# A change to a kernel

A Trainium2 kernel in Tile. Each change is traced through the code before it is run; then its result is given, and at the end why.

## The inputs

From the reference program:

~~~python
D_MODEL = 1024
BATCH = 1
SEQ = 2048
DEPTH = 1
HEAD_DIM = 64
N_HEADS = D_MODEL // HEAD_DIM
N_SB_HEADS = N_HEADS // 2
N_CA_HEADS = N_HEADS - N_SB_HEADS
D_SB = N_SB_HEADS * HEAD_DIM
D_CA = N_CA_HEADS * HEAD_DIM
D_IN = 3 * D_SB + 3 * D_CA
D_FF = 4 * D_MODEL
CHUNK = 64
LEFT_CHUNKS = 8
BAND = (LEFT_CHUNKS + 1) * CHUNK
REL_CLIP = 128
N_REL = 2 * REL_CLIP + 1
Q_BLOCK = 128
EPS = 1e-6
NEG_INF = -1e30
kernel_name = "hybrid_stickbreak_chunkrel_adaln_encoder"
_drawn_inputs = setup_inputs
def setup_inputs(seed: int = 0) -> dict:
    key = jax.random.key(seed)
    ks = jax.random.split(key, 16)
    f32 = jnp.float32
    x = jax.random.normal(ks[0], (BATCH, SEQ, D_MODEL), f32)
    c = jax.random.normal(ks[1], (BATCH, D_MODEL), f32)
    g_norm1 = 1.0 + 0.01 * jax.random.normal(ks[2], (DEPTH, D_MODEL), f32)
    w_in = jax.random.normal(ks[3], (DEPTH, D_MODEL, D_IN), f32) * D_MODEL ** -0.5
    g_q = 1.0 + 0.01 * jax.random.normal(ks[4], (DEPTH, HEAD_DIM), f32)
    g_k = 1.0 + 0.01 * jax.random.normal(ks[5], (DEPTH, HEAD_DIM), f32)
    rel_bias = 0.1 * jax.random.normal(ks[6], (DEPTH, N_CA_HEADS, N_REL), f32)
    w_o = jax.random.normal(ks[7], (DEPTH, D_MODEL, D_MODEL), f32) * D_MODEL ** -0.5
    g_norm2 = 1.0 + 0.01 * jax.random.normal(ks[8], (DEPTH, D_MODEL), f32)
    w1 = jax.random.normal(ks[9], (DEPTH, D_MODEL, D_FF), f32) * D_MODEL ** -0.5
    w2 = jax.random.normal(ks[10], (DEPTH, D_FF, D_MODEL), f32) * D_FF ** -0.5
    w_ada = jax.random.normal(ks[11], (DEPTH, D_MODEL, 6 * D_MODEL), f32) * (0.5 * D_MODEL ** -0.5)
    b_ada = 0.01 * jax.random.normal(ks[12], (DEPTH, 6 * D_MODEL), f32)
    return {"x": x, "c": c, "g_norm1": g_norm1, "w_in": w_in, "g_q": g_q, "g_k": g_k,
            "rel_bias": rel_bias, "w_o": w_o, "g_norm2": g_norm2, "w1": w1, "w2": w2,
            "w_ada": w_ada, "b_ada": b_ada}
def setup_inputs(seed=0):
    import zlib
    import numpy as np
    out = dict(_drawn_inputs(seed))
    spreads = {}
    factors = {'g_norm1': 8.0, 'g_q': 8.0, 'g_k': 8.0, 'rel_bias': 8.0, 'g_norm2': 8.0, 'b_ada': 3.443}
    for name, (base, spread) in spreads.items():
        noise = np.random.default_rng([zlib.crc32(name.encode()), seed]).standard_normal(out[name].shape)
        drawn = base * np.exp(spread * noise) if base else spread * noise
        out[name] = __import__('jax').numpy.asarray(drawn.astype(out[name].dtype))
    for name, factor in factors.items():
        out[name] = (out[name] * factor).astype(out[name].dtype)
    return out
~~~

## The kernel

This version passes the check below. Parts that the changes do not touch are left out, as marked.

~~~python
from contextlib import ExitStack
from itertools import product
import concourse.bass as bass
import concourse.tile as tile
from concourse import mybir
from concourse.masks import make_identity
from concourse._compat import with_exitstack
F32 = mybir.dt.float32
F32R = mybir.dt.float32r
BF16 = mybir.dt.bfloat16
AF = mybir.ActivationFunctionType
ALU = mybir.AluOpType
AX = mybir.AxisListType
PSUM = bass.MemoryType.PSUM
DRAM = bass.MemoryType.DRAM
P = 128
S = 2048
D = 1024
HD = 64
NH = 8
DFF = 4096
KT = D // P
TB = 512
NTB = S // TB
CW = 256
NEG = -1e30
EPS = 1e-6
class Ordered:
    def __init__(self, tc, eng):
        self.tc, self.eng = tc, eng
    def __getattr__(self, name):
        f = getattr(self.eng, name)
        return lambda *x, **y: self.tc.keep_in_program_order(f(*x, **y))
class Banks:
    def __init__(self, *homes):
        self.homes = list(homes)
    def tile(self, shape, dtype, tag, name):
        pl, tag, bufs = self.homes.pop(0)
        self.homes.append((pl, tag, bufs))
        return pl.tile(shape, dtype, tag=tag, name=name, bufs=bufs)
class Later:
    def __init__(self):
        self.jobs = []
    def add(self, ticks, job):
        self.jobs.append([ticks, job])
    def tick(self):
        for j in self.jobs:
            j[0] -= 1
        now = [j for j in self.jobs if j[0] <= 0]
        self.jobs = [j for j in self.jobs if j[0] > 0]
        for j in now:
            j[1]()
    def flush(self):
        while self.jobs:
            self.jobs.pop(0)[1]()
@with_exitstack
def encoder_kernel(ctx, tc, xT, c, g1, g2, w_in, w_rest, gqk, bias, w_o, w1, w2, w_ada, b_ada, out):
    nc = tc.nc
    act, dve, pool, sp = nc.scalar, nc.vector, nc.gpsimd, nc.sync
    pe = Ordered(tc, nc.tensor)
    osp = Ordered(tc, nc.sync)
    WIN = 640
    cpool = ctx.enter_context(tc.tile_pool(name="cpool", bufs=1))
    dram = ctx.enter_context(tc.tile_pool(name="dram", bufs=1, space=DRAM))
    rp = ctx.enter_context(tc.tile_pool(name="rp", bufs=2))
    rows = {}
    ring = ctx.enter_context(tc.tile_pool(name="ring", bufs=3))
    padr = ctx.enter_context(tc.tile_pool(name="padr", bufs=1, side="right"))
    padr.tile([P, 56], F32, tag="pad", name="padr")
    pz = ctx.enter_context(tc.tile_pool(name="pz", bufs=4, space=PSUM))
    zb, db = (pz, "z", 4), (pz, "ps", 2)
    dense = Banks(db)
    hx = ctx.enter_context(ExitStack())
    hxp = hx.enter_context(tc.tile_pool(name="hxp", bufs=KT))
    def scratch(name, shape, *counts):
        return {i: dram.tile(shape, F32, name=name + "_".join(map(str, i))) for i in product(*map(range, counts))}
    scr_q = scratch("scr_q", [P, 2, TB], 2, NTB, NH // 2)
    scr_k = scratch("scr_k", [2, P, TB], 2, NTB, NH // 2)
    scr_v = scratch("scr_v", [NH // 2, P, TB // P, 2 * HD], 2, NTB, 2)
    scr_m = scratch("scr_m", [P, 2, TB], NTB, KT)
    scr_x = scratch("scr_x", [P, TB], NTB, KT)
    scr_w = scratch("scr_w", [P, KT, 2, CW], 4)
    scr_wv = scratch("scr_wv", [P, KT, 2, TB], 2)
    scr_wo = scratch("scr_wo", [P, 2, KT, P], KT)
    scr_b = scratch("scr_b", [P, WIN], NH)
# ... lines 86 to 99 stand in the diff
    pool.memset(zero, 0.0)
    mhalf = cpool.tile([P, 2 * NH], F32, name="mhalf")
    pool.memset(mhalf, -0.5)
    gcol = cpool.tile([P, 2, KT], F32, name="gcol")
    gqk_sb = cpool.tile([P, 2], F32, name="gqk_sb")
    gqk_s = cpool.tile([P, 2], F32, name="gqk_s")
    bcol = cpool.tile([P, 6 * KT], F32, name="bcol")
    mod = cpool.tile([P, 6 * KT], F32, name="mod")
    aff = cpool.tile([P, 2, KT], F32, name="aff")
    cols = cpool.tile([P, 184], F32, name="cols")
    pool.memset(cols, 0.0)
    small = {t: [cols[:, 8 * (4 * i + j) : 8 * (4 * i + j) + 1] for j in range(4)] for i, t in enumerate(("m0", "m1", "l", "r"))}
    def column(tag):
        small[tag].append(small[tag].pop(0))
        return small[tag][-1]
    later = Later()
    def split(hi, lo, src, lo_eng=None):
        act.copy(hi, src)
        (lo_eng or dve).tensor_tensor(lo, src, hi.bitcast(F32), op=ALU.subtract)
    def rsqrt(y, v, t):
        n = v.shape[-1]
        pool.tensor_tensor(y, v, mhalf[:, :n], op=ALU.pow)
        pool.tensor_tensor(t, y, y, op=ALU.mult)
        pool.tensor_tensor(t, t, v, op=ALU.mult)
        pool.tensor_scalar(t, t, -0.5, 1.5, op0=ALU.mult, op1=ALU.add)
        pool.tensor_tensor(y, y, t, op=ALU.mult)
    def norm_sums(pl, src, tg, eng=None):
        acc = pl.tile([P, TB], F32, tag="nsa", name=f"nsa{tg}")
        for k in range(KT):
            x = src(k)
            if k == 0:
                act.activation(acc, x, AF.Square)
                continue
            sq = pl.tile([P, TB], F32, tag="nsq", name=f"nsq{tg}_{k}")
            act.activation(sq, x, AF.Square)
            (eng or dve).tensor_tensor(acc, acc, sq, op=ALU.add)
        return acc
    def norm_columns(pp, acc, tg):
        pv = pp.tile([P, TB], F32, tag="ps", name=f"pv{tg}")
        for i in range(4):
            pe.matmul(pv[:, i : i + 1], acc[:, i * P : (i + 1) * P], ones[:, 0:1], start=True, stop=True)
        return pv
    def norm_powers(pl, pv, tg):
        v = pl.tile([P, 4], F32, tag="nv", name=f"nv{tg}")
        dve.tensor_scalar(v, pv[:, 0:4], 1.0 / D, EPS, op0=ALU.mult, op1=ALU.add)
        y = pl.tile([P, 4], F32, tag="ny", name=f"ny{tg}")
        t = pl.tile([P, 4], F32, tag="nt", name=f"nt{tg}")
        rsqrt(y, v, t)
        return y
    def norm_diagonal(pl, y, tg):
        dg = pl.tile([P, 4, P], F32, tag="ndg", name=f"ndg{tg}", bufs=1)
        dve.tensor_tensor(
            dg, ident.unsqueeze(1).to_broadcast([P, 4, P]), y.unsqueeze(2).to_broadcast([P, 4, P]), op=ALU.mult
        )
        return dg
    def norm_rstd(pl, pp, acc, tg, meanwhile=None):
        y = norm_powers(pl, norm_columns(pp, acc, tg), tg)
        if meanwhile:
            meanwhile()
        return norm_diagonal(pl, y, tg)
    def norm_spread(pp, dg, tg):
        pr = pp.tile([P, TB], F32, tag="ps", name=f"pr{tg}")
        for i in range(4):
            pe.matmul(pr[:, i * P : (i + 1) * P], ones, dg[:, i, :], start=True, stop=True)
        return pr
    def norm_apply(which, x, k, dst, pl, tg):
        j = 3 * which * KT + k
        a, b = aff[:, which, k : k + 1], mod[:, j : j + 1]
        hi, lo = dst[k][:, 0, :], dst[k][:, 1, :]
        act.activation(x, x, AF.Identity, scale=a, bias=b)
        split(hi, lo, x)
    def mm3(ps, st_hi, st_lo, mv_hi, mv_lo, first, last, more=False):
        pe.matmul(ps, st_hi, mv_hi, start=first, stop=False, skip_group_check=more)
        pe.matmul(ps, st_hi, mv_lo, start=False, stop=False, skip_group_check=more)
        pe.matmul(ps, st_lo, mv_hi, start=False, stop=last, skip_group_check=more)
    def store_qk(kind, ca, ps, st, pair, tb, g=None):
        if g is None:
            split(st[:, 0, :], st[:, 1, :], ps)
        else:
            act.activation(st[:, 0, :], ps, AF.Copy, scale=g)
            dve.scalar_tensor_tensor(st[:, 1, :], ps, g, st[:, 0, :].bitcast(F32), op0=ALU.mult, op1=ALU.subtract)
        at = (ca, tb, pair)
        sp.dma_start(scr_k[at].rearrange("l d t -> d l t") if kind else scr_q[at], st.bitcast(F32))
    stores, drain = [], []
    def residual(g, n, ps, xr):
        dve.scalar_tensor_tensor(xr, ps, mod[:, 2 * KT + n : 2 * KT + n + 1], xr, op0=ALU.mult, op1=ALU.add)
        stores.append(lambda: sp.dma_start(scr_x[g, n], xr))
# ... lines 187 to 192 left out
    pa, er = ctx.enter_context(ExitStack()), ctx.enter_context(ExitStack())
    if True:
        xp = er.enter_context(tc.tile_pool(name="xp", bufs=KT + 2, side="right"))
        adaw = er.enter_context(tc.tile_pool(name="adaw", bufs=4, side="right"))
        hp = er.enter_context(tc.tile_pool(name="hp", bufs=1, side="right"))
        np_ = pa.enter_context(tc.tile_pool(name="np_", bufs=2))
        padn = pa.enter_context(tc.tile_pool(name="padn", bufs=1))
        padn.tile([P, 32], F32, tag="pad", name="padn")
        stp = pa.enter_context(tc.tile_pool(name="stp", bufs=6))
        wp = pa.enter_context(tc.tile_pool(name="wp", bufs=WT))
        ppc = er.enter_context(tc.tile_pool(name="ppC", bufs=1, space=PSUM))
# ... lines 204 to 234 left out
        def weight_parts(key, m):
            f, p = key
            w = w_tile(f"{f}_{p}_{m}")
            wts.setdefault(key, []).append(w)
# ... lines 239 to 265 left out
        def project(key, tb, ht, last):
# ... lines 267 to 287 left out
            for tt in range(4):
                ps = pp.tile([P, TB], F32, tag="ps", name=f"pt{nm}_{tt}")
# ... lines 290 to 298 left out
                if kind == 2:
                    if tt % 2 == 0:
                        svs = [
                            stp.tile([P, NH // 2, 2, 2, HD], F32R, tag="st", name=f"sv{nm}_{tt}_{hf}") for hf in range(2)
                        ]
                    for hf, sv in enumerate(svs):
                        half = ps[:, hf * CW : (hf + 1) * CW].rearrange("p (h d) -> p h d", d=HD)
# ... lines 306 to 316 left out
                dve.tensor_reduce(v, sq.rearrange("p (h d) -> p h d", d=HD), axis=AX.X, op=ALU.add)
                dve.tensor_scalar(v, v, 1.0 / HD, EPS, op0=ALU.mult, op1=ALU.add)
# ... lines 319 to 321 left out
                def scale(tt=tt, ps=ps, y=y):
                    q = stp.tile([P, TB], F32, tag="qh", name=f"qh{nm}_{tt}", bufs=6)
                    qh.append(q)
                    dve.tensor_tensor(
                        q.rearrange("p (h d) -> p h d", d=HD), ps.rearrange("p (h d) -> p h d", d=HD),
                        y.unsqueeze(2).to_broadcast([P, NH, HD]), op=ALU.mult,
                    )
                scales.append([0, scale])
                if tt == 3:
                    def turn(n):
                        pt = pq.tile([P, TB], F32, tag="ps", name=f"px{nm}_{n}")
                        for i in range(4):
                            pe.transpose(pt[:, i * P : (i + 1) * P], qh[i][:, n * P : (n + 1) * P], ident)
                        store_qk(kind, 1, pt, stage(f"{nm}_{n}"), n, tb, gqk_s[:, kind : kind + 1])
# ... lines 336 to 347 left out
        def prepare_bias(h):
            b = stp.tile([P, WIN], F32, tag="bg", name=f"b{h}", bufs=2)
            sp.dma_start(b, bias[h])
            def rest():
                pool.memset(b[0:HD, WIN - HD :], NEG)
                pool.memset(b[HD:P, 0:HD], NEG)
# ... lines 354 to 365 left out
        def load_x(tb, q=None):
            xts[tb] = []
            for k in range(KT):
                xt = xp.tile([P, TB], F32, tag="xt", name=f"xt{tb}_{k}")
                (q or sp).dma_start(xt, xT[k * P : (k + 1) * P, tb * TB : (tb + 1) * TB])
                xts[tb].append(xt)
        def start_norm(tb, wait, more):
            tg = f"a{tb}"
            acc = norm_sums(np_, lambda k: xts[tb][k], tg)
            def second():
                dg = norm_rstd(np_, pq, acc, tg)
# ... lines 377 to 397 left out
        act.activation(cg[:, 0:1], zero, AF.Sigmoid)
# ... lines 399 to 404 left out
        def load_first(k):
            if k % 2 == 0:
                wraw.append(ring.tile([P, 2, 3, CW], F32, tag="r8", name=f"wf{k}"))
# ... lines 408 to 416 left out
        acc = norm_sums(np_, lambda k: xts[3][k], "a3")
# ... lines 418 to 420 left out
        dg = norm_rstd(np_, pq, acc, "a3", lambda: ada_column(KT, adas[KT]))
# ... lines 422 to 497 left out
                start_norm(1, 5, 3)
            if (job, n) == ((0, 10, 2), 0):
                norms.flush()
                end_norm(1, h_tile(1))
                load_x(0)
                behind.add(2, lambda: start_norm(0, 3, 2))
            if (job, n) == ((1, 6, 1), 2):
                norms.flush()
                end_norm(0, h_tile(0))
            if (job, n) == ((1, 6, 0), 1):
                sp.dma_start(scr_h, whole[0].bitcast(F32))
        def run_job(n):
            nonlocal credit
            key, t = jobs[n][:2], jobs[n][2]
            last = n + 1 == len(jobs) or jobs[n + 1][:2] != key
            load_raws()
            if last and key != keys[-1]:
                after = keys[keys.index(key) + 1]
                coming.extend((after, m) for m in range(len(wts.get(after, ())), count[after]))
            bank = project(key, t, hts[t], last)
            for b in range(2 if key[1] < 4 else 4):
                hook(jobs[n], b)
                next(bank)
                behind.tick()
                norms.tick()
                later.tick()
                credit += (2.4 if key[0] else 1.65) if key[1] > 3 else 1.0 * key[0]
                while todo and credit > 0:
                    cost, job = todo.pop(0)
                    job()
                    credit -= cost
            for _ in bank:
                pass
            assert not coming
        for n in range(len(jobs) - 1):
            run_job(n)
        for _, job in todo:
            job()
        todo.clear()
        behind.flush()
        affine(1)
    er.close()
    ph = ctx.enter_context(ExitStack())
    if True:
        kp0 = ph.enter_context(tc.tile_pool(name="kp0", bufs=3, side="right"))
        zp = ph.enter_context(tc.tile_pool(name="zp", bufs=6, side="right"))
        zw = ph.enter_context(tc.tile_pool(name="zw", bufs=12, side="right"))
        ppo = ctx.enter_context(tc.tile_pool(name="ppo", bufs=2, space=PSUM))
        ab = (ppo, "acc", 2)
        ldq = osp
        sp = nc.sync
        def load_q(ca, h, g):
            q = kp0.tile([P, 2, TB], F32R, tag="q", name=f"q{ca}_{h}_{g}")
            r = (h % 2) * HD
            for dup in range(2):
                ldq.dma_start(q[dup * HD : (dup + 1) * HD, :, :].bitcast(F32), scr_q[ca, g, h // 2][r : r + HD])
            return q
        def load_k(ca, h, tb, n, nm):
            k = (kp1 if ca else kp0).tile([P, n * TB], F32R, tag=f"k{ca}", name=f"k{ca}_{h}_{nm}")
            r = (h % 2) * HD
            for i in range(n):
                for l in range(2):
                    ldq.dma_start(
                        k[l * HD : (l + 1) * HD, i * TB : (i + 1) * TB].bitcast(F32),
                        scr_k[ca, tb + i, h // 2][l, r : r + HD],
                    )
            return k
        def load_v(ca, h, tb, n, nm):
            v = (kp1 if ca else kp0).tile([P, n * TB // P, 2 * HD], F32R, tag=f"v{ca}", name=f"v{ca}_{h}_{nm}", bufs=3 if ca == 0 else 2)
            for i in range(n):
                ldq.dma_start(
                    v[:, i * 4 : i * 4 + 4].bitcast(F32),
                    scr_v[ca, tb + i, h // 4][h % 4],
                )
            return v
        def finish(u):
            r = (u.h % 2) * HD
            q = HD - r
            if u.h % 2 == 0:
                pend["o"] = op.tile([P, TB], F32, tag="o", name=f"o{u.nm}")
# ... lines 578 to 586 stand in the diff
            q = act if u is units[-1] else sp
            q.dma_start(scr_m[u.g, u.ca * 4 + u.h // 2], os.bitcast(F32))
            if u.ca and u.h == NH - 1 and u.g > 0:
                filler.append(Filler(outproj, u.g))
        pend = {}
        class Unit:
            def __init__(self, h, g, first, last):
                self.h, self.g, self.first, self.last = h, g, first, last
                self.nm = f"{self.ca}_{h}_{g}"
                self.ws = []
                self.wt = {}
            def transposes(self, j):
                kb, q0, q1 = self.blocks[j]
                nm = f"{self.nm}_{kb}"
                wt = pz.tile([P, TB], F32, tag="z", name=f"wt{nm}")
                for qi in range(q0, q1):
                    pe.transpose(wt[:, qi * P : (qi + 1) * P], self.weights(qi, kb), ident)
                self.wt[j] = wt
            def parts(self, j):
                kb, q0, q1 = self.blocks[j]
                nm = f"{self.nm}_{kb}"
                wt = self.wt[j]
                wh = wtp.tile([P, TB], F32R, tag="wth", name=f"wth{nm}")
                wl = wtp.tile([P, TB], F32R, tag="wtl", name=f"wtl{nm}")
                cols = slice(q0 * P, q1 * P)
                split(wh[:, cols], wl[:, cols], wt[:, cols])
                self.wt[j] = (wh, wl, cols, kb)
            def values(self, j):
                if j == 0 and self.first:
                    pend["acc"] = ppo.tile([P, TB], F32, tag="acc", name=f"acc{self.nm}")
                self.acc = pend["acc"]
                wh, wl, cols, kb = self.wt.pop(j)
                end = self.last and j == len(self.blocks) - 1
                pe.matmul(self.acc[:, cols], self.v[:, kb, :], wh[:, cols], start=self.first and j == 0, stop=False)
                pe.matmul(self.acc[:, cols], self.v[:, kb, :], wl[:, cols], start=False, stop=end)
                if end:
                    soon.append(lambda: finish(self))
        class SB(Unit):
            ca = 0
            def __init__(self, h, g, c):
                self.c = c
                super().__init__(h, g, c == g, c == NTB - 1)
                self.nm += f"_{c}"
                self.diag = c == g
                self.weight = 0.7 if self.diag else 1.0
                self.blocks = [(kb, 0, kb + 1 if self.diag else 4) for kb in (3, 2, 1, 0)]
            def load(self):
                if self.first:
                    pend["q"] = load_q(0, self.h, self.g)
                    pend["last"] = [None] * 4
                self.q = pend["q"]
                self.carry = pend["last"]
                self.k = load_k(0, self.h, self.c, 1, f"{self.g}_{self.c}")
            def load_values(self):
                self.v = load_v(0, self.h, self.c, 1, f"{self.g}_{self.c}")
            def scores(self, qi):
                nm = f"{self.nm}_{qi}"
                c0 = qi * P if self.diag else 0
                n = TB - c0
# ... lines 646 to 654 stand in the diff
                n = TB - c0
                z = self.z
                b = zw.tile([P, TB], F32, tag="w", name=f"b{nm}")
# ... lines 658 to 667 stand in the diff
                self.carry[qi] = pt[:, n : n + 1]
                self.ws.append((b, c0))
            def soft2(self, qi):
                pass
            def weights(self, qi, kb):
                w, c0 = self.ws[qi]
                return w[:, kb * P - c0 : (kb + 1) * P - c0]
        class CA(Unit):
            ca = 1
            def __init__(self, h, g):
                super().__init__(h, g, True, True)
                self.weight = 0.9 * (1 if g < NTB - 1 else 0.75)
                self.nk = min(2 * TB, S - g * TB)
                order = [3] + [kb for kb in (4, 2, 1, 0, 5, 6, 7) if kb < self.nk // P]
                self.blocks = [(kb, max(0, kb - 4), min(4, kb + 1)) for kb in order]
            def load(self):
                h, g, nk = self.h, self.g, self.nk
                self.q = load_q(1, h, g)
                self.k = load_k(1, h, g, nk // TB, f"{g}")
                self.bt = op.tile([P, WIN], F32, tag="bias", name=f"bias{h}_{g}", bufs=2)
                n = min(WIN, nk)
                sp.dma_start(self.bt[:, :n], scr_b[h,][:, :n])
            def load_values(self):
                self.v = load_v(1, self.h, self.g, self.nk // TB, f"{self.g}")
            def size(self, qi):
                n = min(WIN, self.nk - qi * P)
                return n, min(n, TB)
            def scores(self, qi):
                nm = f"{self.nm}_{qi}"
                n, hn = self.size(qi)
                if qi == 0 and n > hn:
                    self.tails = pz.tile([P, TB], F32, tag="z", name=f"ct{nm}")
                    for i in range(STEPS):
                        t = self.tails[:, i * P : (i + 1) * P]
                        ks = slice(i * P + TB, i * P + WIN)
                        for l in range(2):
                            pe.matmul(t, self.q[:, l, i * P : (i + 1) * P], self.k[:, ks], start=l == 0, stop=l == 1)
                self.z = z = pz.tile([P, TB], F32, tag="z", name=f"cz{nm}")
                ks = slice(qi * P, qi * P + hn)
                for l in range(2):
                    pe.matmul(z[:, :hn], self.q[:, l, qi * P : (qi + 1) * P], self.k[:, ks], start=l == 0, stop=l == 1)
            def tail(self, qi):
                nm = f"{self.nm}_{qi}"
                n, hn = self.size(qi)
                s = zp.tile([P, WIN], F32, tag="p", name=f"s{nm}")
                m = 3e38
                if n > hn:
                    m = column("m0")
                    t = self.tails[:, qi * P : (qi + 1) * P]
                    dve.tensor_tensor_reduce(s[:, hn:n], t, self.bt[:, hn:n], -1.0, 3e38, ALU.add, ALU.min, m)
                self.sm[qi] = (s, m)
            def soft1(self, qi):
                nm = f"{self.nm}_{qi}"
                n, hn = self.size(qi)
                if qi == 0:
                    self.sm = {}
                    self.tail(0)
                self.s, m = self.sm.pop(qi)
                self.m = column("m1")
                dve.tensor_tensor_reduce(
                    self.s[:, :hn], self.z[:, :hn], self.bt[:, :hn], -1.0, m, ALU.add, ALU.min, self.m
                )
                if qi < STEPS - 1:
                    self.tail(qi + 1)
            def soft2(self, qi):
                nm = f"{self.nm}_{qi}"
                n = min(WIN, self.nk - qi * P)
                e = zw.tile([P, WIN], F32, tag="w", name=f"e{nm}")
                l = column("l")
                r = column("r")
                act.activation(e[:, :n], self.s[:, :n], AF.Exp, bias=self.m, scale=-1.0, accum_out=l)
                self.ws.append(e)
                def scale():
                    dve.reciprocal(r, l)
                    pool.tensor_tensor(e[:, :n], e[:, :n], r.to_broadcast([P, n]), op=ALU.mult)
                first.append(scale)
            def weights(self, qi, kb):
                return self.ws[qi][:, (kb - qi) * P : (kb - qi + 1) * P]
        RESTS = {"wait": 4, "start": 3}
        resident = {}
        svs = []
        turn = [0]
        class Filler:
# ... lines 751 to 754 left out
            def fetch(self, n):
                while len(self.tiles) < n:
                    pl = (hx2, hxp, hxp)[turn[0] % 3]
                    turn[0] += 1
                    for k in range(len(self.tiles), len(self.tiles) + KT // 2):
                        t = pl.tile([P, 2, TB], F32R, tag="hx", name=f"fx{turn[0]}_{k}")
                        sp.dma_start(t.bitcast(F32), self.src(k))
                        self.tiles.append(t)
# ... lines 763 to 766 left out
            def load(self):
                if self.loaders:
                    self.ws.append(self.loaders.pop(0)())
# ... lines 770 to 777 left out
        def fill_qkv(self, tb, ht, pieces):
# ... lines 779 to 808 left out
            for n, piece in enumerate(pieces):
# ... lines 810 to 814 left out
                for j in range(banks):
# ... lines 816 to 818 left out
                    for k in range(KT):
                        if j == banks - 1:
                            while coming and coming[0][0] <= k:
                                nxt.append(coming.pop(0)[1]())
# ... lines 823 to 831 left out
                    def keep():
                        if piece not in wide:
                            st = fp.tile([P, 2, TB], F32R, tag="st", name=f"st{nm}")
                            store_qk(piece // 2, 0, ps, st, piece % 2 * 2 + j, tb)
                        else:
                            if j % 2 == 0:
                                svs[:] = [
                                    fp.tile([P, NH // 2, 2, 2, HD], F32R, tag="st", name=f"sv{nm}_{hf}") for hf in range(2)
                                ]
                            for hf, sv in enumerate(svs):
                                half = ps[:, hf * CW : (hf + 1) * CW].rearrange("p (h d) -> p h d", d=HD)
                                split(sv[:, :, j % 2, 0, :], sv[:, :, j % 2, 1, :], half)
                                if j % 2:
                                    sp.dma_start(
                                        scr_v[piece // 6, tb, hf][:, :, j - 1 : j + 1, :].rearrange("h p t e -> p h (t e)"),
                                        sv.rearrange("p h t l d -> p h (t l d)").bitcast(F32),
                                    )
                        if j == banks - 1:
                            have.add((piece, tb))
                    yield keep
        def outproj(self, g):
# ... lines 853 to 862 left out
            for n in range(KT):
# ... lines 864 to 866 left out
                if n + 2 < KT:
                    ws.append(load(n + 2))
# ... lines 869 to 881 left out
        def finish_row(g, n, ps, xr):
# ... lines 883 to 888 left out
            def square():
                sq = rows[g] if n == 0 else op.tile([P, TB], F32, tag="otmp", name=f"sq{g}_{n}")
                act.activation(sq, xr, AF.Square)
                if n:
                    soon.append(lambda: add(sq))
            def add(sq):
                pool.tensor_tensor(rows[g], rows[g], sq, op=ALU.add)
                if n == KT - 1:
                    later.add(3, second)
            def second():
                pv = norm_columns(dense, rows[g], f"m{g}")
                def powers():
                    y = norm_powers(op, pv, f"m{g}")
                    later.add(2, lambda: spread(y))
                later.add(1, powers)
            def spread(y):
                dg = norm_diagonal(op, y, f"m{g}")
                later.add(2, lambda: third(dg))
            def third(dg):
                pr = dense.tile([P, TB], F32, tag="ps", name=f"prm{g}")
                for i in range(4):
                    pe.matmul(pr[:, i * P : (i + 1) * P], ones, dg[:, i, :], start=True, stop=True)
                later.add(1, lambda: dve.tensor_copy(rows[g], pr))
            if n == 0:
                rows[g] = rp.tile([P, TB], F32, tag="r", name=f"r{g}")
            soon.append(square)
        LAG = 8
        STEPS = 4
        AVLAG = 3
        CAP = 5
        units = []
        for g in range(NTB - 1, -1, -1):
            units += [SB(h, g, c) for h in range(NH) for c in range(g, NTB)]
            units += [CA(h, g) for h in range(NH)]
        have = set()
        filler = [Filler(fill_qkv, 1, hts[1], (2, 3, 10, 0, 1)), Filler(fill_qkv, 0, None, (2, 3, 4, 10, 0, 1))]
        work = 14 * 48.0 + 5 * KT * KT * 3 / 2
        weight = STEPS * sum(u.weight for u in units) + LAG * 0.6
        credit = 0.0
        rest = 0
        late, soon, first = [], [], []
        def fill(part, more=0):
            nonlocal credit, rest, work, weight
            credit = min(credit, CAP) + part * (work - credit) / (weight * 0.95) + more
            weight -= part
            rest = max(0, rest - 1)
            while credit >= 1 and filler and not rest:
                got = next(filler[0].gen, None)
                if got is None:
                    filler.pop(0)
                elif got == "ahead":
                    for f in filler[1:2]:
                        f.ahead()
                elif callable(got):
                    soon.append(got)
                    rest = 1
                elif got in RESTS:
                    rest = RESTS[got]
                else:
                    credit -= got
                    work -= got
        def force(f):
            got = next(f.gen, None)
            if callable(got):
                got()
            return None if got is None else callable(got)
        def load(u):
            need = (10,) if u.ca else (2, 3, 0, 1) + ((4,) if u.g == 0 else ())
            if u.g < 2:
                while not all((p, u.g) in have for p in need):
                    for job in soon:
                        job()
                    soon.clear()
                    force(filler[0])
            u.load()
        def value(u, j):
            u.values(j)
        VST = 2
        AHEAD = 2
        for u in units[:AHEAD]:
            load(u)
        run_job(len(jobs) - 1)
        units[0].scores(0)
        later.flush()
        pa.close()
        hx2 = hx.enter_context(tc.tile_pool(name="hx2", bufs=KT // 2))
        xrp = hx.enter_context(tc.tile_pool(name="xrp", bufs=3))
        kp1 = ph.enter_context(tc.tile_pool(name="kp1", bufs=3, side="right"))
        op = ph.enter_context(tc.tile_pool(name="op", bufs=2))
        pado = ph.enter_context(tc.tile_pool(name="pado", bufs=1))
# ... lines 979 to 984 stand in the diff
        for i in range(len(steps) + LAG):
            if i % STEPS == 0:
                if i // STEPS + AHEAD < len(units):
                    load(units[i // STEPS + AHEAD])
            vi = i - VST
            if vi >= 0 and vi % STEPS == 0 and vi // STEPS < len(units):
                units[vi // STEPS].load_values()
            front, fs = steps[i] if i < len(steps) else (None, 0)
            back, bs = steps[i - LAG] if i >= LAG else (None, 0)
            done = list(soon)
            soon.clear()
            js = []
            if back is not None:
                nb = len(back.blocks)
                js = range(nb * bs // STEPS, nb * (bs + 1) // STEPS)
            for j in js:
                back.transposes(j)
            if front is not None:
                front.soft1(fs)
            while first:
                first.pop(0)()
            for j in js:
                back.parts(j)
                late.append((back, j))
            if front is not None:
                front.soft2(fs)
            for job in done:
                job()
            while len(late) > AVLAG:
                value(*late.pop(0))
            if i + 1 < len(steps):
                u, st = steps[i + 1]
                u.scores(st)
            fill(front.weight if front else 0.6, turns.get(i, 0))
            later.tick()
        for u, j in late:
            value(u, j)
        while soon:
            soon.pop(0)()
        later.flush()
    sp = osp
    drain.append(True)
    ph.close()
    NP = DFF // P // 2
    HK = KT // 2
    PRODUCTS = (1, 6, 5, 7, 2, 3, 4)
    scr_hid = scratch("scr_hid", [P, 2, TB], 2, 8, NP // 2)
    scr_s = scratch("scr_s", [P, 2, TB], 7, NP // 2)
    pm = ctx.enter_context(ExitStack())
    if True:
        opp = pm.enter_context(tc.tile_pool(name="opp", bufs=8, side="right"))
        tp = pm.enter_context(tc.tile_pool(name="tp", bufs=7, side="right"))
        spare = pm.enter_context(tc.tile_pool(name="spare", bufs=1, side="right"))
        accp = pm.enter_context(tc.tile_pool(name="accp", bufs=12, side="right"))
        hop = {k: pm.enter_context(tc.tile_pool(name=f"hop{k}", bufs=1, side="right")) for k in range(2)}
        np2 = pm.enter_context(tc.tile_pool(name="np2", bufs=2, side="right"))
        pp = Banks(zb, zb, ab, db, zb, zb, ab, db)
        def operand(src, nm, eng=None, dst=None):
            o = opp.tile([P, 2, TB], F32R, tag="op", name=f"op{nm}") if dst is None else dst
            split(o[:, 0, :], o[:, 1, :], src, eng)
            return o
        homes = [ring, ring, spare, ring]
        def raw_pair(shape, dtype, name):
            homes.append(homes.pop(0))
            return homes[-1].tile(shape, dtype, tag="r8", name=name)
        def column_sum(eng, out, a, b, op):
            eng.tensor_tensor(out, a, b, op=op)
            return out
        def temp(nm):
            return tp.tile([P, TB], F32, tag="t", name=f"t{nm}")
        def kept(nm):
            return accp.tile([P, TB], F32, tag="c", name=f"c{nm}")
        def bank(nm):
            return pp.tile([P, TB], F32, tag="ps", name=f"ps{nm}")
        steps, jobs = [], {}
        def at(n, job):
            jobs.setdefault(n, []).append(job)
        hops = {}
        def norm2(tb, step):
            acc = rp.tile([P, TB], F32, tag="r", name=f"r{tb}")
# ... lines 1065 to 1068 left out
            def add(k):
                x = xs.pop(k)
                act.activation(x if k else acc, x, AF.Square)
                if k:
                    dve.tensor_tensor(acc, acc, x, op=ALU.add)
            def second():
                dg = norm_rstd(np2, pp, acc, f"m{tb}")
                def third():
                    pr = bank(f"r{tb}")
                    for i in range(4):
                        pe.matmul(pr[:, i * P : (i + 1) * P], ones, dg[:, i, :], start=True, stop=True)
                    dve.tensor_copy(acc, pr)
                    rows[tb] = acc
# ... lines 1082 to 1133 left out
        class First(Step):
# ... lines 1135 to 1169 left out
            def run(self):
# ... lines 1171 to 1189 left out
                if i == 2:
# ... lines 1191 to 1193 left out
                    self.keep(1, d["c11"])
                if i == 3:
                    c12 = self.hidden(column_sum(dve, d["v"], ps, d["v"], ALU.add))
                    def rest():
                        t1 = column_sum(dve, kept(f"a{nm}"), c12, d["c11"], ALU.subtract)
                        self.keep(5, t1)
                        d["t2"] = column_sum(dve, kept(f"b{nm}"), d["c22"], t1, ALU.subtract)
                        self.keep(6, d["t2"])
                        self.keep(7, column_sum(dve, c12, d["c22"], c12, ALU.subtract))
                    later.add(2, rest)
                if i == 4:
                    c21 = self.hidden(column_sum(dve, d["u"], ps, d["u"], ALU.add), 2)
                    def end():
                        self.keep(4, column_sum(dve, kept(f"e{nm}"), c21, d["t2"], ALU.subtract))
                        del First.pair[self.mb, self.j]
                    later.add(2, end)
            def hidden(self, c, i=None):
                act.activation(c, c, AF.Relu)
                act.activation(c, c, AF.Square)
                if i:
                    self.keep(i, c)
                return c
            def keep(self, i, src):
                sp.dma_start(scr_hid[self.mb, i, self.j // 2][:, self.j % 2, :], src)
        def second_sums(j, step):
            t = []
            def load():
                t.append(raw_pair([P, 2, 2, TB], F32, f"w2s_{j}"))
# ... lines 1222 to 1232 left out
        class Second(Step):
# ... lines 1234 to 1254 left out
            def run(self):
# ... lines 1256 to 1258 left out
                if i not in (1, 6, 5):
                    if j == NP // 2 - 1:
                        self.load_base()
                    if NP // 2 + 2 < j <= NP // 2 + 2 + HK:
                        self.base(j - NP // 2 - 3)
# ... lines 1264 to 1277 left out
            def base(self, n):
# ... lines 1279 to 1337 left out
        for mb in (1, 0):
            begin = len(steps)
            steps += [First(mb, j, i) for j in range(NP) for i in PRODUCTS]
            for j in range(NP):
                f = steps[begin + 7 * j]
                if mb:
                    second_sums(j, begin + 7 * j + 2)
                if j > mb:
                    at(begin + max(7 * j - 13, 2 if mb else -6), f.load)
                    at(begin + 7 * j - 9, f.fetch)
            if not mb:
                at(begin - 8, steps[begin].load)
# ... lines 1350 to 1358 left out
            for n in range(begin + 7 * NP, len(steps), 2):
# ... lines 1360 to 1387 left out
        hop.update({k: pm.enter_context(tc.tile_pool(name=f"hop{k}", bufs=1)) for k in (2, 3)})
# ... lines 1389 to 1451 left out
~~~

## The check

Each version is built for the chip and then run in the instruction-level simulator with its race detector on. The run must end, and the outputs must be finite and agree with the reference within bounds. A version can fail by a data race, a semaphore race, a deadlock, NaN or inf, wrong values, a read of memory that it has not written, or a refusal by the build. The simulator fills memory that was never written with NaN and refuses most reads of bytes that still belong to an earlier tile. Tile gives a tile its slot at its first write; tiles of one tag take their slots in the order in which the code first writes them, while other ready work may be reordered; a deadlock over slots is found when the kernel is built.

## Change 1, to the kernel above

~~~diff
--- before.py
+++ after.py
@@ -86,14 +86,6 @@
     scr_h = dram.tile([P, KT, 2, TB], F32, name="scr_h")
     ident = cpool.tile([P, P], F32, name="ident")
     make_identity(nc, ident)
-    identb = cpool.tile([P, P], BF16, name="identb")
-    dve.tensor_copy(identb, ident)
-    maskb = cpool.tile([P, P], BF16, name="maskb")
-    pool.memset(maskb, 0.0)
-    pool.affine_select(
-        out=maskb, in_=maskb, pattern=[[1, P]], base=0, channel_multiplier=-1,
-        compare_op=ALU.is_gt, fill=NEG,
-    )
     ones = cpool.tile([P, P], F32, name="ones")
     pool.memset(ones, 1.0)
     zero = cpool.tile([P, 1], F32, name="zero")
@@ -578,9 +570,11 @@
             o = pend["o"]
             tmp = op.tile([P, TB], F32, tag="otmp", name=f"otmp{u.nm}")
             act.copy(tmp[r : r + HD, :], u.acc[q : q + HD, :])
-            dve.tensor_tensor(o[r : r + HD, :], u.acc[r : r + HD, :], tmp[r : r + HD, :], op=ALU.add)
-            if u.h % 2:
-                soon.append(lambda: keep(u, o))
+            def add():
+                dve.tensor_tensor(o[r : r + HD, :], u.acc[r : r + HD, :], tmp[r : r + HD, :], op=ALU.add)
+                if u.h % 2:
+                    soon.append(lambda: keep(u, o))
+            soon.append(add)
         def keep(u, o):
             os = op.tile([P, 2, TB], F32R, tag="os", name=f"os{u.nm}", bufs=1)
             split(os[:, 0, :], os[:, 1, :], o, pool)
@@ -646,9 +640,7 @@
                 self.z = z = pz.tile([P, TB], F32, tag="z", name=f"z{nm}")
                 qs = slice(qi * P, (qi + 1) * P)
                 pe.matmul(z[:, :n], self.q[:, 0, qs], self.k[:, c0:], start=True, stop=False)
-                pe.matmul(z[:, :n], self.q[:, 1, qs], self.k[:, c0:], start=False, stop=not self.diag)
-                if self.diag:
-                    pe.matmul(z[:, :P], identb, maskb, start=False, stop=True)
+                pe.matmul(z[:, :n], self.q[:, 1, qs], self.k[:, c0:], start=False, stop=True)
             def soft1(self, qi):
                 nm = f"{self.nm}_{qi}"
                 c0 = qi * P if self.diag else 0
@@ -658,10 +650,10 @@
                 pt = zp.tile([P, TB + 1], F32, tag="p", name=f"p{nm}")
                 act.activation(b[:, :n], z[:, :n], AF.Sigmoid, scale=0.125)
                 act.activation(z[:, :n], z[:, :n], AF.Sigmoid, scale=-0.125)
-                before = ones[:, 0:1] if self.diag else self.carry[qi]
+                before, begin = (zero, diagonal[:, :n]) if self.diag else (self.carry[qi], zero.to_broadcast([P, n]))
                 pool.tensor_copy(pt[:, 0:1], before)
                 dve.tensor_tensor_scan(
-                    pt[:, 1 : n + 1], z[:, :n], zero.to_broadcast([P, n]), 1.0 if self.diag else before,
+                    pt[:, 1 : n + 1], z[:, :n], begin, 0.0 if self.diag else before,
                     op0=ALU.mult, op1=ALU.add,
                 )
                 pool.tensor_tensor(b[:, :n], b[:, :n], pt[:, :n], op=ALU.mult)
@@ -979,6 +971,10 @@
         pado.tile([P, 80], F32, tag="pad", name="pado")
         fp = ph.enter_context(tc.tile_pool(name="fp", bufs=3))
         wtp = ph.enter_context(tc.tile_pool(name="wtp", bufs=4))
+        dgp = ph.enter_context(tc.tile_pool(name="dgp", bufs=1))
+        diagonal = dgp.tile([P, TB], F32, name="diagonal")
+        pool.memset(diagonal[:, P:], 0.0)
+        pool.tensor_copy(diagonal[:, :P], ident)
         ldq = sp
         steps = [(u, st) for u in units for st in range(STEPS)]
         turns = {STEPS * n: 4 if u.ca else 8 for n, u in enumerate(units) if n and u.ca != units[n - 1].ca}
~~~

### Trace

1. The hunks, in order.
 - Constants: `identb` and `maskb` leave `cpool`, two tiles of 128 BF16 columns, 256 bytes per partition each.
 - `finish`: the DVE add into `o` moves into a closure `add` put on `soon`. Tags `otmp` and `o` and the `acc` PSUM tile are read one step later.
 - `SB.scores`: the third matmul into `z` on diagonal units goes, and the second always has `stop=True`.
 - `SB.soft1`: for diagonal units the first column is `zero`, the scan starts at 0.0, and the added operand is `diagonal[:, :n]`.
 - Pool `dgp`, one tile `diagonal` [P, 512] F32 (2048 bytes), written by a Pool memset and a Pool copy of `ident`.

2. What the old mask did. In `affine_select`, the pattern `[[1, P]]` with `channel_multiplier=-1` gives i - p, and `is_gt` keeps 0 where i > p and fills NEG elsewhere. With the identity stationary, `z[p, i]` received NEG for i <= p. So `b` was 0 there and the second sigmoid was 1. The prefix `pt[p, i]` was therefore 1 up to i = p + 1, and then the product of sigmoids of the kept keys.

3. What the new scan does. The state becomes z·state + diagonal, since `op0=ALU.mult, op1=ALU.add`.
 - Row p = 5: columns 0 to 4 give 0·z + 0 = 0. Column 5 gives 0·z + 1 = 1, stored in `pt[:, 6]`. Column 6 gives z[6]·1, stored in `pt[:, 7]`.
 - The weight is `b[i]·pt[i]`. For i <= 5 the prefix is 0; at i = 6 it is 1; at i = 7 it is z[6]. This equals the old result at every column.
 - Row 0: `pt[:, 0]` is 0 and `pt[:, 1]` is 1. Row 127: `pt[:, 128]` is 1.
 - An unmasked sigmoid is finite, so 0·z raises no NaN.

4. Is the identity aligned for each `qi`? `c0 = qi * P` on a diagonal unit, and `z[:, 0]` is key `c0`, so the diagonal block is always the first 128 columns. At qi = 0, n = 512 and all of `diagonal` is read; at qi = 1, n = 384; at qi = 3, n = 128 and only the identity half is read. The shapes match `z[:, :n]`. The carry at qi = 3, row 127, is `pt[:, 128]` = 1, as before. Non-diagonal units get the old operands through the other branch.

5. Accumulation flags. The group in `z` is now start=True, stop=False, then start=False, stop=True. The Trainium skill's PSUM page says that the first matmul clears the bits and that the last flag has no observable effect on hardware. The group is complete and no later matmul adds to it.

6. Legality of operands. The scan takes `z` from PSUM and `diagonal` from SBUF. The PSUM page allows a VectorE instruction one PSUM tensor input, and there is one here. Pool touches `pt`, `zero`, `diagonal` and `ident`, all in SBUF, so its ban on PSUM is kept. All start at partition 0.

7. Is `diagonal` defined and written before it is read? The only call before the new lines is `units[0].scores(0)`, which does not name it. The first `front.soft1(fs)` is inside the loop after `dgp`. Columns 128 to 511 come from the memset and 0 to 127 from the copy, so all 512 are written. `ident` comes from `make_identity`. `begin` is local to `soft1`, and the later outer `begin = len(steps)` does not collide. The tile dies with `ph.close()`, and no printed line reads it afterwards.

8. Is a printed use of `identb` or `maskb` left? The deleted matmul is the only printed reader apart from the deleted `affine_select`, which reads `maskb`. The omitted lines cannot be checked.

9. The delayed add and `acc`. The last value of a head's last unit puts `finish` on `soon`. The next step runs the ACT copy and queues `add`; the step after runs `add`; an odd head's `keep` runs one more step later. `acc` has two slots, and the third accumulation begins a whole further head later. A head takes at least four steps, so the DVE read is written into the program before the matmul that reuses the bank. Tile orders the two.

10. Does tag `otmp`, with two slots, deadlock now that `tmp` lives a step longer? The other user is `square`, whose tile is read by its own `add` one step later. Take the worst step f, with `done` = [add_{x-1}, square_x, finish, finish_row_y].
 - The reader of sq_{x-1} runs before sq_x is written. Then `tmp` is the second live tile.
 - `soon` becomes [add_x, add of `tmp`, square_y]. At f + 1 both readers precede the write of sq_y.
 - `fill` admits one callable per step, since `rest = 1` ends its loop, and finishes are several steps apart.
 So no third tile is first written ahead of a needed reader, and the suspicion closes at `soon`'s order.

11. Tag `o`: it is allocated in the even head's `finish`, first written in that head's `add`, completed by the odd head's `add`, and read by `keep`, which is queued from inside that `add`. Each closure holds its own `o`, `u` and `tmp`. The next pair's tile comes at least four steps after the odd finish, and there are two slots.

12. Do the drains run the extra link? `for job in soon` in `load` also visits items appended during iteration, so finish, add and keep all run before `soon.clear()`. At the end `while soon: soon.pop(0)()` does the same. The final outproj filler is appended from `keep` one step later, which only shifts it.

13. Space in the attention phase, in bytes per partition, assuming `xrp` holds [P, 512] tiles:
 - `rp` 4096, `ring` 24576, `padr` 224, `hxp` 32768, `hx2` 16384, `xrp` 6144.
 - `kp1` 12288 + 8192, `op` 19456 plus about 192 small, `pado` 320, `fp` 12288, `wtp` 16384.
 - `kp0` 24576, `zp` 15360, `zw` 30720, `cpool` about 2944 before.
 The old sum is about 226912. The new one is that less 512 plus 2048, about 228448. The SBUF page gives 224 KiB = 229376 active, and about 208 KiB after descriptor scratch. The passing version already exceeds 212992, so that lower figure is not the limit in force here. Against 229376 some 928 bytes remain. Omitted tiles could take part of that, so the fit is likely but not shown.

14. Neighbours. The new Pool memset and copy stand before the loop, and Tile places their waits against the old owners of the region once `pa` has closed. No hand-written semaphore is removed.

15. Weighing. Scan values, flags, names and slot lifetimes all close. The riskiest new access is the scan's read of `diagonal[:, :n]`, closed by the memset and copy that precede the loop. The remaining exposure is the thin space margin and an unseen use of the removed constants. The forecast is a pass.

Verdict before the run: it passes the check (chance of passing: 84 in 100).

### Result

The version passed the check. It also gave the right result on a Trainium2 chip.

## Why change 1 passed

A near version failed with a data race:

~~~text
PsumBankConflict: PSUM bank conflict (core 0): PE WRITE(z0_0_3_3_0_3919) and the earlier PE WRITE(z0_0_3_3_0_3919) both use PSUM bank 5, partitions 0-31, and nothing orders them: the earlier instruction is PE instruction #1794 and engine PE is only synchronized with PE instructions through #1736. PSUM collision: two Tensor Engine matmuls from different row tiles (stationary operands at SBUF partitions 0 and 64, tiling mode 64x128) write the same PSUM bank quadrant (partitions 0-127 and 0-127) without ordering. The PE array runs different row tiles of one tiling mode concurrently; on trn2 this is NRT error 1004 (PSUM_COLLISION) at 4 or more fp32 columns per matmul and silently wrong sums at 1 [cut]
~~~

From that version to this one (the hunks that bear on the fault; 2 others are left out):

~~~diff
--- before.py
+++ after.py
@@ -647,8 +641,5 @@
                 qs = slice(qi * P, (qi + 1) * P)
                 pe.matmul(z[:, :n], self.q[:, 0, qs], self.k[:, c0:], start=True, stop=False)
-                pe.matmul(z[:, :n], self.q[0:HD, 1, qs], self.k[0:HD, c0:], start=False, stop=False)
-                pe.matmul(z[:, :n], self.q[HD:, 1, qs], self.k[HD:, c0:], start=False, stop=not self.diag)
-                if self.diag:
-                    pe.matmul(z[:, :P], identb, maskb, start=False, stop=True)
+                pe.matmul(z[:, :n], self.q[:, 1, qs], self.k[:, c0:], start=False, stop=True)
             def soft1(self, qi):
                 nm = f"{self.nm}_{qi}"
@@ -660,8 +651,8 @@
                 act.activation(b[:, :n], z[:, :n], AF.Sigmoid, scale=0.125)
                 act.activation(z[:, :n], z[:, :n], AF.Sigmoid, scale=-0.125)
-                before = ones[:, 0:1] if self.diag else self.carry[qi]
+                before, begin = (zero, diagonal[:, :n]) if self.diag else (self.carry[qi], zero.to_broadcast([P, n]))
                 pool.tensor_copy(pt[:, 0:1], before)
                 dve.tensor_tensor_scan(
-                    pt[:, 1 : n + 1], z[:, :n], zero.to_broadcast([P, n]), 1.0 if self.diag else before,
+                    pt[:, 1 : n + 1], z[:, :n], begin, 0.0 if self.diag else before,
                     op0=ALU.mult, op1=ALU.add,
                 )
@@ -981,4 +972,8 @@
         fp = ph.enter_context(tc.tile_pool(name="fp", bufs=3))
         wtp = ph.enter_context(tc.tile_pool(name="wtp", bufs=4))
+        dgp = ph.enter_context(tc.tile_pool(name="dgp", bufs=1))
+        diagonal = dgp.tile([P, TB], F32, name="diagonal")
+        pool.memset(diagonal[:, P:], 0.0)
+        pool.tensor_copy(diagonal[:, :P], ident)
         ldq = sp
         steps = [(u, st) for u in units for st in range(STEPS)]
~~~

The scores are no longer masked, so the scan must do the masking. In `SB.soft1` a diagonal unit starts at 0.0 and adds `diagonal[:, :n]`. On row p the state stays 0 before column p, becomes 1 there, and is then multiplied by `z`. `pt` is therefore 0 through index p and 1 at p + 1, so `b * pt` gives the old weights. `pool.memset(diagonal[:, P:], 0.0)` and `pool.tensor_copy(diagonal[:, :P], ident)` write all 512 columns before the loop that first calls `soft1`.

The near version differs in `scores`. It cut the second product into `self.q[0:HD, 1, qs]` and `self.q[HD:, 1, qs]`, both accumulating into `z[:, :n]`. The message names stationary operands at partitions 0 and 64, tiling mode 64x128, both writing bank 5. The tile name and those partitions identify these two matmuls, for diagonal unit head 0, g 3, c 3, qi 0.

The deciding rule is in the message and the Trainium skill's PSUM page: different row tiles of one tiling mode must not write one bank quadrant at the same time, and software must order them. `pe.matmul(z[:, :n], self.q[:, 1, qs], self.k[:, c0:], start=False, stop=True)` spans all 128 partitions, so both matmuls into `z` use the whole array height and no row tiles arise.

The trace in hindsight. The forecast was right. Steps 3, 4 and 7 decide it: the scan's values, the alignment at `c0`, and the writes of `diagonal` before its reader. Step 4 has one slip, "only the identity half is read": at qi = 3 the 128 columns are a quarter of 512. Step 7 has one too: `units[0].scores(0)` is not the only earlier call, since `load(u)` runs `u.load()` on the first two units before the new lines; `SB.load` does not name `diagonal` either, so its conclusion stands. The sums of step 13 recount correctly (226912, 228448, 928 left). It rested on an assumed `xrp` shape and on left-out tiles, and the result settles the fit. Step 8 rested on left-out lines, and the build settles that too. Step 10 rested partly on the left-out part of `finish_row`. Step 5 checked only the accumulation flags; the full-height matmuls of this version leave no row-tile hazard there.

To carry over. When a mask is moved from the scores into a scan, compute the scan's prefix row by row at the diagonal and check who writes its added operand first. When a matmul accumulation is split by contraction rows, check whether the pieces become different row tiles writing one PSUM bank.
